# A change to a kernel

A Trainium2 kernel in Tile for eight cores. Each change is traced through the code before it is run; then its result is given, and at the end why.

## The inputs

From the reference program:

~~~python
D_MODEL = 1024
BATCH = 1
SEQ = 512
DEPTH = 1
MEM_LEN = 256
EPS = 1e-6
MIX_WIDTH = D_MODEL
ML_WIDTH = MIX_WIDTH // 2
DA_WIDTH = MIX_WIDTH - ML_WIDTH
ML_HEADS = 4
ML_HEAD_DIM = ML_WIDTH // ML_HEADS
ML_CHUNK = 64
CONV_WIDTH = 4
DA_HEADS = 4
DA_VDIM = DA_WIDTH // DA_HEADS
DA_QK_DIM = DA_VDIM // 2
Q_BLOCK = 128
CA_HEADS = 4
CA_HEAD_DIM = D_MODEL // CA_HEADS
PEER_HEADS = 8
PEER_KEYS = 128
PEER_EXPERTS = PEER_KEYS * PEER_KEYS
PEER_TOPK = 16
PEER_DKEY = 128
PEER_HALF = PEER_DKEY // 2
PEER_BLOCK = 128
IN_SPLITS = (2 * ML_WIDTH,
             ML_WIDTH,
             ML_WIDTH,
             ML_HEADS,
             ML_HEADS,
             2 * DA_HEADS * DA_QK_DIM,
             2 * DA_HEADS * DA_QK_DIM,
             DA_WIDTH)
IN_WIDTH = sum(IN_SPLITS)
SPLIT_IDX = tuple(int(c) for c in np.cumsum(IN_SPLITS)[:-1])
kernel_name = "hymba_mlstm_diffattn_peer_layer"
~~~

The reference program's inputs, by name, type and shape, before any split over the cores:

~~~text
x: bfloat16 [1, 512, 1024]
mem: bfloat16 [1, 256, 1024]
norm_mix_g: bfloat16 [1, 1024]
w_in: bfloat16 [1, 1024, 3592]
conv_w: bfloat16 [1, 4, 1024]
b_igate: bfloat16 [1, 4]
b_fgate: bfloat16 [1, 4]
ml_norm_g: bfloat16 [1, 512]
lambda_q1: bfloat16 [1, 64]
lambda_k1: bfloat16 [1, 64]
lambda_q2: bfloat16 [1, 64]
lambda_k2: bfloat16 [1, 64]
da_norm_g: bfloat16 [1, 512]
w_out: bfloat16 [1, 1024, 1024]
norm_ca_g: bfloat16 [1, 1024]
norm_mem_g: bfloat16 [1, 1024]
w_cq: bfloat16 [1, 1024, 1024]
w_ck: bfloat16 [1, 1024, 1024]
w_cv: bfloat16 [1, 1024, 1024]
w_co: bfloat16 [1, 1024, 1024]
norm_ffn_g: bfloat16 [1, 1024]
w_pq: bfloat16 [1, 1024, 1024]
sub_keys: bfloat16 [1, 8, 2, 128, 64]
peer_u: bfloat16 [1, 16384, 1024]
peer_v: bfloat16 [1, 16384, 1024]
final_norm_g: bfloat16 [1024]
~~~

## The kernel

This version passes the check below. Parts that the changes do not touch are left out, as marked.

~~~python
from contextlib import ExitStack
import numpy as np
import concourse.bass as bass
from concourse import mybir
F32 = mybir.dt.float32
BF = mybir.dt.bfloat16
U32 = mybir.dt.uint32
I32 = mybir.dt.int32
ALU = mybir.AluOpType
ACTF = mybir.ActivationFunctionType
AX = mybir.AxisListType
# ... lines 12 to 18 stand in the diff
        "peer_u": (None, ("core_a", "core_b", "hbm"), None),
        "peer_v": (None, ("core_a", "core_b", "hbm"), None),
        "w_ck": (None, None, ("core_a", "core_b", "hbm")),
        "w_cv": (None, None, ("core_a", "core_b", "hbm")),
    }
def kernel(tc, ins, outs):
    nc = tc.nc
    out = outs[0]
    pe, dve, act, pool, sp = nc.tensor, nc.vector, nc.scalar, nc.gpsimd, nc.sync
    ds = bass.ds
    es = ExitStack()
    cst = es.enter_context(tc.tile_pool(name="cst", bufs=1))
    psp = es.enter_context(tc.tile_pool(name="psp", bufs=6, space=bass.MemoryType.PSUM))
# ... lines 32 to 38 stand in the diff
        return psu.tile(list(shape), dt, name="ub")
    ident_f = cst.tile([128, 128], F32, name="ident_f")
    ident_b = cst.tile([128, 128], BF, name="ident_b")
    ident4 = cst.tile([128, 32], BF, name="ident4")
    qmask = cst.tile([128, 4], F32, name="qmask")
    ones_f = cst.tile([128, 128], F32, name="ones_f")
    mhalf = cst.tile([128, 8], F32, name="mhalf")
    iota_b = cst.tile([128, 128], BF, name="iota_b")
    iota_r = cst.tile([128, 128, 16], BF, name="iota_r")
    uT = cst.tile([128, 8, 2048], BF, name="uT")
    skT = cst.tile([128, 8, 128], BF, name="skT")
    gvec = cst.tile([128, 50], F32, name="gvec")
# ... lines 51 to 59 left out
    kvp = ca.enter_context(tc.tile_pool(name="kvp", bufs=1))
# ... lines 61 to 64 left out
    mx_ = ExitStack()
    mp = mx_.enter_context(tc.tile_pool(name="mp", bufs=1))
    order = ExitStack()
    order.enter_context(tc.manual_schedule(engines={PE_, ACT_, SP_, DVE_}))
    xt = mp.tile([128, 4, 1024], BF, name="xt")
    for j in range(0, 4, 2):
        sp.dma_start(out=xt[:, j:j + 2, :], in_=ins["x"][0, j * 128:(j + 2) * 128, :].rearrange("(j p) d -> p j d", p=128))
    pool.memset(ones_f[:], 1.0)
    pool.memset(mhalf[:], -0.5)
    pool.affine_select(ident_f[:], ones_f[:], pattern=[[-1, 128]], compare_op=ALU.is_equal, fill=0.0, base=0, channel_multiplier=1)
    pool.affine_select(ident_b[:], ones_f[:], pattern=[[-1, 128]], compare_op=ALU.is_equal, fill=0.0, base=0, channel_multiplier=1)
    pool.iota(iota_b[:], pattern=[[1, 128]], base=0, channel_multiplier=0, allow_small_or_imprecise_dtypes=True)
    up = mp.tile([128, 128], F32, name="up")
    pool.affine_select(up[:], ones_f[:], pattern=[[1, 128]], compare_op=ALU.is_ge, fill=0.0, base=0, channel_multiplier=-1)
    tri = mp.tile([128, 128], F32, name="tri")
    pool.memset(tri[:], 0.0)
    pool.affine_select(tri[:], tri[:], pattern=[[1, 128]], compare_op=ALU.is_ge, fill=1.0e30, base=0, channel_multiplier=-1)
    vrow0 = [mp.tile([8, 128], BF, name=f"vrow0{n}") for n in range(2)]
    for n, nm in enumerate(("norm_mix_g", "norm_mem_g")):
        act.dma_start(out=vrow0[n][:], in_=ins[nm][0, :].rearrange("(k p) -> k p", p=128))
    warm = mp.tile([1, 8], F32, name="warm")
    act.activation(warm[:], ones_f[0:1, 0:8], ACTF.Exp)
    pid = nc.partition_id()
    hd = pid % 4
    br = pid // 4
    wvo = mp.tile([128, 8, 256], BF, name="wvo")
    wqk = mp.tile([128, 8, 256], BF, name="wqk")
    wg = mp.tile([128, 8, 8], BF, name="wg")
    va_ = mp.tile([10, 128], BF, name="vrowa")
# ... lines 94 to 101 stand in the diff
    sp.dma_start(out=wqk[:, :, 128:256], in_=wslice(br * 1544 + pid * 128 + 512))
    sp.dma_start(out=va_[0:8, :], in_=ins["conv_w"][0].rearrange("i (c q) -> i c q", c=2)[:, :, ds(hd * 128, 128)])
    sp.dma_start(out=va_[8:9, :], in_=ins["ml_norm_g"][0:1, ds(hd * 128, 128)])
    sp.dma_start(out=va_[9:10, :], in_=ins["da_norm_g"][0:1, ds(hd * 128, 128)])
    sp.dma_start(out=wg[:], in_=ins["w_in"][0, :, 2048:2056].rearrange("(k p) c -> p k c", p=128))
    sp.dma_start(out=wvo[:, :, 0:128], in_=wslice(br * 1544 + pid * 128 + 1024))
    sp.dma_start(out=wvo[:, :, 128:256], in_=wslice(pid * 128 + 1536))
    memt = mp.tile([128, 2, 1024], BF, name="memt")
    sp.dma_start(out=memt[:], in_=ins["mem"][0].rearrange("(j p) d -> p j d", p=128))
    for n, nm in enumerate(("lambda_q1", "lambda_k1", "lambda_q2", "lambda_k2")):
        sp.dma_start(out=lamv[0:1, n, :], in_=ins[nm][0:1, :])
    for n, nm in enumerate(("norm_ca_g", "norm_ffn_g")):
        sp.dma_start(out=vrow[8 * n:8 * n + 8, :], in_=ins[nm][0, :].rearrange("(k p) -> k p", p=128))
    sp.dma_start(out=vrow[16:24, :], in_=ins["final_norm_g"][:].rearrange("(k p) -> k p", p=128))
    wkv = mp.tile([128, 8, 256], BF, name="wkv")
    sp.dma_start(out=wkv[:, :, 0:128], in_=ins["w_ck"][0].rearrange("(k p) c -> p k c", p=128))
    sp.dma_start(out=wkv[:, :, 128:256], in_=ins["w_cv"][0].rearrange("(k p) c -> p k c", p=128))
    xo = mp.tile([64, 1024], BF, name="xo")
    sp.dma_start(out=xo[:], in_=ins["x"][0, ds(pid * 64, 64), :])
    skraw = mp.tile([128, 8, 2, 64], BF, name="skraw")
# ... lines 122 to 128 stand in the diff
            sp.dma_start(out=t[:, k:k + 4, :], in_=ins[nm][0, k * 128:(k + 4) * 128, :].rearrange("(k p) c -> p k c", p=128))
        return t
    w_out = load_w("w_out")
    w_cq = load_w("w_cq")
    def u_load(e, where):
        ut = where.tile([128, 1024], BF, name="ut")
        sp.dma_start(out=ut[:], in_=ins["peer_u"][0, e * 128:(e + 1) * 128, :])
        return ut
    u_raw = {e: u_load(e, stg) for e in range(UPRE)}
    g_mix, g_mem, g_ca, g_ffn, g_fin = (gvec[:, 8 * n:8 * n + 8] for n in range(5))
    xT = mp.tile([128, 8, 512], BF, name="xT")
    qk_hl, vo_hl, kv_hl = ([uT[:, :, 256 * (2 * i + n):256 * (2 * i + n + 1)] for n in range(2)] for i in range(3))
    memT = uT[:, :, 1536:1792]
    wgf = mp.tile([128, 8, 8], F32, name="wgf")
    wg_hl = [mp.tile([128, 8, 8], BF, name=f"wg{n}") for n in range(2)]
    ss = mp.tile([128, 6], F32, name="ss")
    rs = mp.tile([128, 6], F32, name="rs")
    junk = mp.tile([128, 1024], BF, name="junk")
    junk2 = mp.tile([128, 1024], BF, name="junk2")
    va = mp.tile([128, 4, 129], F32, name="va")
    zo = mp.tile([128, 4, 128], F32, name="zo")
    gall = mp.tile([128, 4, 8], F32, name="gall")
    rbc = mp.tile([128, 768], F32, name="rbc")
    dg4 = mp.tile([128, 4, 128], F32, name="dg4")
    hout = mp.tile([128, 4, 128], F32, name="hout")
    gsel = mp.tile([128, 1], F32, name="gsel")
    sm = mp.tile([128, 64], F32, name="sm")
    nlam = mp.tile([128, 1], F32, name="nlam")
    zq = mp.tile([128, 515], F32, name="zq")
    zk = mp.tile([128, 515], F32, name="zk")
    mrow = mp.tile([1, 512], F32, name="mrow")
    pool.memset(va[:, :, 128:129], 1.0)
    def square(j):
        if j % 2 == 0:
            act.activation(junk[:], xt[:, j, :], ACTF.Square, accum_out=ss[:, j:j + 1])
        else:
# ... lines 165 to 171 stand in the diff
    def proj_vo(with_o, js):
        w = 256 if with_o else 128
        for j in js:
            ps = ubank()
            for k in range(8):
                for n, ww in enumerate(vo_hl):
                    pe.matmul(ps[:, 0:w], xT[:, k, j * 128:(j + 1) * 128], ww[:, k, 0:w], start=(k == 0 and n == 0), stop=(k == 7 and n == 1))
            act.activation(va[:, j, 0:128], ps[:, 0:128], ACTF.Copy, scale=rs[:, j:j + 1])
            if with_o:
                act.activation(zo[:, j, :], ps[:, 128:256], ACTF.Copy, scale=rs[:, j:j + 1])
    def u_tile(e, ut):
        pb = ubank([128, 1024], BF)
        for k in range(8):
            pe.transpose(pb[:, k * 128:(k + 1) * 128], ut[:, k * 128:(k + 1) * 128], ident_b[:])
        for c, cp in enumerate((act.copy, dve.tensor_copy)):
            cp(uT[:, 4 * c:4 * c + 4, e * 128:(e + 1) * 128], pb[:, 512 * c:512 * c + 512].rearrange("p (a b) -> p a b", a=4))
    def memory_k():
        ps = ubank()
        for k in range(8):
            for n, ww in enumerate(kv_hl):
                pe.matmul(ps[:, 0:256], ww[:, k, 0:128], memT[:, k, :], start=(k == 0 and n == 0), stop=(k == 7 and n == 1))
        rstd_rows(4, 2, 512)
        dve.tensor_tensor(kts[:], ps[:, 0:256], rbc[:, 512:768], ALU.mult)
    def memory_v():
        for j in range(2):
            ps = ubank()
            for k in range(8):
                for n, ww in enumerate(kv_hl):
                    pe.matmul(ps[:, 0:128], memT[:, k, j * 128:(j + 1) * 128], ww[:, k, 128:256], start=(k == 0 and n == 0), stop=(k == 7 and n == 1))
            act.activation(vs[:, 0, j, :], ps[:, 0:128], ACTF.Copy, scale=rs[:, 4 + j:5 + j])
            dve.scalar_tensor_tensor(vs[:, 1, j, :], ps[:, 0:128], rs[:, 4 + j:5 + j], vs[:, 0, j, :], ALU.mult, ALU.subtract)
    def side_work():
        pb = ubank([128, 1024], BF)
        for k in range(8):
            pe.transpose(pb[:, k * 64:(k + 1) * 64], xo[:, k * 128:(k + 1) * 128], ident_b[0:64, 0:64])
        act.copy(x_own[:], pb[:, 0:512].rearrange("p (k t) -> p k t", k=8))
        pb = ubank([128, 1024], BF)
        for k in range(8):
            pe.transpose(pb[:, k * 128:(k + 1) * 128], skraw[:, k].rearrange("p c d -> p (c d)"), ident_b[:])
        act.copy(skT[:], pb[:].rearrange("p (a b) -> p a b", a=8))
        pb = ubank([128, 1024], BF)
        pe.transpose(pb[:, 0:24], vrow[:], ident_b[0:24, 0:24])
        dve.tensor_copy(gvec[:, 16:40], pb[:, 0:24])
    def head_out(psn, scale, extra):
        for i in range(4):
            if extra is None:
# ... lines 218 to 231 stand in the diff
    square(1)
    pb = bank([128, 1024], BF)
# ... lines 234 to 245 stand in the diff
            pe.transpose(pb[:, j * 128:(j + 1) * 128], xt[:, j, k * 128:(k + 1) * 128], ident_b[:])
        (dve.tensor_copy if k else act.copy)(xT[:, k, :], pb[:, 0:512])
# ... lines 248 to 278 stand in the diff
        for k in range(8):
            for j in range(2):
                pe.transpose(pbm[k // 4][:, (k % 4) * 256 + j * 128:(k % 4) * 256 + (j + 1) * 128], memt[:, j, k * 128:(k + 1) * 128], ident_b[:])
# ... lines 282 to 293 stand in the diff
        with ExitStack() as st:
            ml = st.enter_context(tc.tile_pool(name="ml", bufs=1))
            mdg = dg4
            dm = [ml.tile([128, 512 - 128 * j], F32, name=f"dm{j}") for j in range(4)]
# ... lines 298 to 315 stand in the diff
                        for n, ww in enumerate(wg_hl):
                            pe.matmul(psg[:, 8 * j:8 * j + 8], xT[:, k, j * 128:(j + 1) * 128], ww[:, k, :], start=(k == 0 and j == 0 and n == 0), stop=(k == 7 and j == 3 and n == 1), skip_group_check=True)
                dve.tensor_tensor(gall[:], psg[:, 0:32].rearrange("p (j c) -> p j c", j=4), rs[:, 0:4].unsqueeze(2).to_broadcast([128, 4, 8]), ALU.mult)
                dve.tensor_scalar(f, gall[:, :, ds(hd + 4, 1)].rearrange("p j o -> p (j o)"), bif[:, 1:2], None, ALU.add)
# ... lines 320 to 340 stand in the diff
                zevac(1)
                dve.tensor_tensor_scan(mrow[:], ones_f[0:1, 0:1].to_broadcast([1, 512]), pr[0:1, :], 0.0, ALU.mult, ALU.max)
                conv(1)
                proj_vo(True, [0])
                pm = bank()
                pe.matmul(pm[:], ones_f[0:1, :], mrow[:], start=True, stop=True)
                pc2 = bank()
                for j in range(4):
                    pe.matmul(pc2[:, j:j + 1], mrow[0:1, j * 128:(j + 1) * 128], ones_f[0:1, 0:1], start=True, stop=True)
                tanh(1)
                dve.tensor_tensor(mdg[:], pm[:].rearrange("p (a b) -> p a b", a=4), tri[:].unsqueeze(1).to_broadcast([128, 4, 128]), ALU.add)
                fin(1)
                dve.tensor_tensor(enm, Fc, pc2[:, 0:4], ALU.add)
                act.activation(enm, enm, ACTF.Exp, scale=-1.0)
                for j in range(4):
                    if j < 3:
# ... lines 357 to 368 stand in the diff
                dn, s2 = sm[:, 32:36], sm[:, 36:40]
                u, rr = sm[:, 40:44], sm[:, 44:48]
                def chain(q):
                    dve.scalar_tensor_tensor(dn[:, q], dn[:, q], -1.0, dn[:, q], ALU.mult, ALU.max)
                    dve.tensor_tensor(dn[:, q], dn[:, q], enm[:, q], ALU.max)
                    dve.reciprocal(dn[:, q], dn[:, q])
                    dve.tensor_tensor(u[:, q], dn[:, q], dn[:, q], ALU.mult)
                    dve.tensor_tensor(u[:, q], u[:, q], s2[:, q], ALU.mult)
                    dve.tensor_scalar(u[:, q], u[:, q], 1.0 / 128, EPS, ALU.mult, ALU.add)
                    pool.tensor_tensor(rr[:, q], u[:, q], mhalf[:, q], ALU.pow)
                    dve.scalar_tensor_tensor(rr[:, q], rr[:, q], 0.5, dn[:, q], ALU.mult, ALU.mult)
                    for i in range(q.start, q.stop):
                        dve.scalar_tensor_tensor(hout[:, i, :], psn[i][:, 0:128], rr[:, i:i + 1], zo[:, i, :], ALU.mult, ALU.mult)
                for i in range(4):
                    if i == 3:
                        proj_vo(True, [3])
                        act.activation(zo[:], zo[:], ACTF.Tanh, scale=0.5)
                        dve.tensor_scalar(zo[:], zo[:], 1.0, None, ALU.add)
                        chain(slice(0, 3))
                    ps = bank()
                    psn.append(ps)
                    for j in range(i + 1):
                        pe.matmul(ps[:, 0:129], dm[j][:, (i - j) * 128:(i - j + 1) * 128], va[:, j, :], start=(j == 0), stop=(j == i))
                    act.activation(junk[:, i * 128:(i + 1) * 128], ps[:, 0:128], ACTF.Square, accum_out=s2[:, i:i + 1])
                    dve.tensor_copy(dn[:, i:i + 1], ps[:, 128:129])
                    if i == 3:
                        chain(slice(3, 4))
                memory_k()
# ... lines 397 to 459 stand in the diff
    pv = ps[:].rearrange("p (s t) -> p s t", s=8)
    act.activation(hs[:, :, 0, :], pv, ACTF.Copy, scale=gsel[:])
    dve.scalar_tensor_tensor(hs[:, :, 1, :], pv, gsel[:], hs[:, :, 0, :], ALU.mult, ALU.subtract)
    with tc.collective(replica_groups=GROUPS, shared_outs=[hr[:]], sems=1) as cc:
        (s0,) = cc.sems
        cc.remote_dma_broadcast_einops(hr[:], hs[:], remote_sem=s0, rearrange="R p S h t -> S p R h t")
        cc.wait_inc(s0, 16, acquire=[hr[:]])
    memory_v()
    side_work()
    with tc.collective(replica_groups=GROUPS, shared_outs=[ktr[:], vr[:]], sems=1) as cc:
        (s1,) = cc.sems
        i1 = cc.remote_dma_broadcast_einops(ktr[:], kts[:], remote_sem=s1, repeat="R p f -> S p R f")
# ... lines 472 to 477 stand in the diff
        u_raw[e] = u_load(e, stg2)
    w_co = load_w("w_co")
    w_pq = load_w("w_pq")
    def gemm(w, a, banks):
        where = {}
        for b, (t, ms) in enumerate(banks):
            for i, m in enumerate(ms):
                where[m] = (b, t[:, i * 64:(i + 1) * 64])
        left = [8 * len(ms) for _, ms in banks]
        def step(todo):
            for m, k in todo:
# ... lines 489 to 491 left out
                for n in range(2):
                    pe.matmul(o, w[:, k, m * 128:(m + 1) * 128], a[:, k, n, :], start=(first and n == 0), stop=(left[b] == 0 and n == 1), skip_group_check=True)
# ... lines 494 to 496 left out
    def bcg(ap, n):
        return ap.unsqueeze(2).to_broadcast([128, n, 64])
    def bct(ap, n):
        return ap.unsqueeze(1).to_broadcast([128, n, 64])
    def norm_split(xn, g, nm):
# ... lines 502 to 504 left out
        def half(c):
            q = slice(4 * c, 4 * c + 4)
            dve.tensor_tensor(t[:, q], xn[:, q], bcg(g[:, q], 4), ALU.mult)
            act.copy(a[:, q, 0, :], t[:, q])
            dve.tensor_tensor(a[:, q, 1, :], t[:, q], a[:, q, 0, :], ALU.subtract)
            act.activation(s[:, q], xn[:, q], ACTF.Square)
        return t, a, s, half
    def rstd_bc(s, nm, mul):
        ps = bank()
        for k in range(8):
            pe.matmul(ps[0:64, 0:1], s[:, k, :], ones_f[:, 0:1], start=(k == 0), stop=(k == 7))
        c = cap.tile([64, 2], F32, name="c_" + nm)
        dve.tensor_scalar(c[:, 0:1], ps[0:64, 0:1], 1.0 / 1024, EPS, ALU.mult, ALU.add)
        pool.tensor_tensor(c[:, 1:2], c[:, 0:1], mhalf[0:64, 0:1], ALU.pow)
        dg = cap.tile([64, 64], F32, name="dg_" + nm)
        dve.tensor_scalar(dg[:], ident_f[0:64, 0:64], c[:, 1:2], mul, ALU.mult, ALU.mult)
        def spread():
            ps2 = bank()
            pe.matmul(ps2[:, 0:64], ones_f[0:64, :], dg[:], start=True, stop=True)
            r = cap.tile([128, 64], F32, name="r_" + nm)
            act.copy(r[:], ps2[:, 0:64])
# ... lines 526 to 528 left out
    waiting = list(range(16))
# ... lines 530 to 533 left out
    b0, b1 = bank(), bank()
    gemm(w_out, hr, [(b0, LO), (b1, HI)])([(m, k) for m in R8 for k in R8])
    t1, a1, s1q, half1 = norm_split(x1, g_ca, "1")
    for c, b in enumerate((b0, b1)):
        dve.tensor_tensor(x1[:, 4 * c:4 * c + 4], v4(b), x_own[:, 4 * c:4 * c + 4], ALU.add)
        half1(c)
    hb = [bank(), bank()]
# ... lines 541 to 553 left out
    H4 = [slice(2 * h, 2 * h + 2) for h in range(4)]
    ps4 = []
    for h, q in enumerate(H4):
        dve.tensor_tensor(q1[:, q], hb[h // 2][:, (h % 2) * 128:(h % 2) * 128 + 128].rearrange("p (m t) -> p m t", m=2), bct(r1[:], 2), ALU.mult)
    for h, q in enumerate(H4):
        ps = bank()
        ps4.append(ps)
        for i in range(2):
            pe.matmul(ps[0:64, 0:256], q1[:, 2 * h + i, :], ktr[:, 2 * h + i, :], start=(i == 0), stop=(i == 1))
    for h, q in enumerate(H4):
        dve.tensor_reduce(cs[:, h:h + 1], ps4[h][0:64, 0:256], AX.X, ALU.max, negate=True)
        act.activation(p1[:, h, :], ps4[h][0:64, 0:256], ACTF.Exp, bias=cs[:, h:h + 1], accum_out=cs[:, 4 + h:5 + h])
    for h, q in enumerate(H4):
        dve.reciprocal(cs[:, 8 + h:9 + h], cs[:, 4 + h:5 + h])
        dve.tensor_scalar(pn[:, h, :], p1[:, h, :], cs[:, 8 + h:9 + h], None, ALU.mult)
    def p_t(h):
        pb = bank([128, 1024], BF)
        for j in range(2):
            pe.transpose(pb[:, j * 64:(j + 1) * 64], pn[:, h, j * 128:(j + 1) * 128], ident_b[0:64, 0:64])
        act.copy(pT[:, H4[h]], pb[:, 0:128].rearrange("p (j t) -> p j t", j=2))
    def p_v(h):
        q = H4[h]
        ps = bank()
# ... lines 577 to 580 left out
        act.copy(a2[:, q, 0, :], v4(ps, 2))
        dve.tensor_tensor(a2[:, q, 1, :], v4(ps, 2), a2[:, q, 0, :], ALU.subtract)
# ... lines 583 to 591 left out
    b0, b1 = bank(), bank()
    gemm(w_co, a2, [(b0, LO), (b1, HI)])([(m, k) for k in range(6) for m in R8] + [(m, k) for m in R8 for k in (6, 7)])
    t2, a3, s2q, half2 = norm_split(x2, g_ffn, "2")
    for c, b in enumerate((b0, b1)):
        dve.tensor_tensor(x2[:, 4 * c:4 * c + 4], v4(b), x1[:, 4 * c:4 * c + 4], ALU.add)
        half2(c)
    late(2)
    b0, b1 = bank(), bank()
# ... lines 600 to 606 left out
    with tc.collective(replica_groups=GROUPS, shared_outs=[xbr[:]], sems=1) as cc:
        (s2,) = cc.sems
        cc.remote_dma_broadcast_einops(xbr[:], xbs[:], remote_sem=s2, repeat="R p k t -> S p R k t")
        cc.wait_inc(s2, 16, acquire=[xbr[:]])
# ... lines 611 to 614 left out
    for c, b in enumerate((b0, b1)):
        dve.tensor_tensor(q2[:, c], v4(b), bct(r2[:], 4), ALU.mult)
        act.copy(a4v[:, c, :, 0, :], q2[:, c])
        dve.tensor_tensor(a4v[:, c, :, 1, :], q2[:, c], a4v[:, c, :, 0, :], ALU.subtract)
    order.close()
    ca.close()
    wx.close()
    pp = es.enter_context(tc.tile_pool(name="pp", bufs=1))
# ... lines 623 to 625 left out
    for q in range(4):
        dve.tensor_copy(ident4[32 * q:32 * q + 32, :], ident_b[32 * q:32 * q + 32, 32 * q:32 * q + 32])
        dve.tensor_reduce(qmask[:, q:q + 1], ident_f[:, 32 * q:32 * q + 32], AX.X, ALU.add)
# ... lines 629 to 631 left out
    def scores():
        for b in range(2):
            for c in range(2):
                ps = sc4[b, c] = bank()
# ... lines 636 to 640 left out
    def topk(b):
        tv = pp.tile([128, 2, 2, 16], F32, name=f"tv{b}")
        ti = pp.tile([128, 2, 2, 16], U32, name=f"ti{b}")
        for h in range(2):
            for c in range(2):
# ... lines 646 to 650 left out
                dve.match_replace(tmp[:], v[:, 0:8], s, NEG)
# ... lines 652 to 656 left out
        dve.tensor_tensor(cand[:], tv[:, :, 0, :].unsqueeze(3).to_broadcast(B4), tv[:, :, 1, :].unsqueeze(2).to_broadcast(B4), ALU.add)
        bv = pp.tile([128, 2, 16], F32, name="bv" + str(b))
        bj = pp.tile([128, 2, 16], U32, name="bj" + str(b))
        for h in range(2):
# ... lines 661 to 664 left out
            dve.match_replace(tmp[:], bv[:, h, 0:8], s, NEG)
# ... lines 666 to 670 left out
        dve.tensor_tensor(ge, bv[:], bv[:, :, 0:1].to_broadcast([128, 2, 16]), ALU.subtract)
        act.activation(ge, ge, ACTF.Exp)
        dve.tensor_reduce(gs[:, 0:2], ge, AX.X, ALU.add)
        dve.reciprocal(gs[:, 2:4], gs[:, 0:2])
        dve.tensor_tensor(ge, ge, gs[:, 2:4].unsqueeze(2).to_broadcast([128, 2, 16]), ALU.mult)
# ... lines 676 to 683 left out
        dve.tensor_tensor(ohf, ijf[:].unsqueeze(2).to_broadcast([128, 64, 16]), iota_b[:, 0:16].unsqueeze(1).to_broadcast([128, 64, 16]), ALU.is_equal)
        for n in range(2):
            dve.tensor_tensor(oh[:, n], oh[:, n], tif[:, :, n, :].unsqueeze(2).to_broadcast(B4), ALU.mult)
        dve.tensor_reduce(val[:, 0:2].rearrange("p n h k -> p (n h k)"), ohf, AX.X, ALU.add)
        abg = pp.tile([128, 3, 4, 32], BF, name="abg" + str(b))
        D4 = [128, 3, 4, 32]
        dve.tensor_tensor(abg[:], val[:].rearrange("p n h k -> p n (h k)").unsqueeze(2).to_broadcast(D4), qmask[:].unsqueeze(1).unsqueeze(3).to_broadcast(D4), ALU.mult)
        return abg
    def sel_t(b, abg):
        ps = bank()
# ... lines 694 to 699 left out
    def onehots(b, sel):
        res = []
        for c in range(2):
            oa = pp.tile(O2, BF, name=f"oa{c}")
            ob = pp.tile(O2, BF, name=f"ob{c}")
            def bc(n):
                return sel[:, n, 16 * c:16 * c + 16].unsqueeze(1).to_broadcast(O2)
            dve.tensor_tensor(oa[:], iota_r[:], bc(0), ALU.is_equal)
            dve.tensor_tensor(oa[:], oa[:], bc(2), ALU.mult)
            dve.tensor_tensor(ob[:], iota_r[:], bc(1), ALU.is_equal)
            res.append((oa, ob))
# ... lines 711 to 713 left out
    def gmat(gsd, b, ohs, i0, n):
        for t0 in range(4 * i0, 4 * (i0 + n), 4):
            ps = bank()
# ... lines 717 to 719 left out
            act.copy(gsd[:, :, :, t0:t0 + 4].rearrange("p s i t -> p t (s i)"), ps[:].rearrange("p (t c) -> p t c", t=4))
# ... lines 721 to 726 left out
    def experts(e):
        ps = ubank()
        for k in range(8):
            pe.matmul(ps[:], uT[:, k, e * 128:(e + 1) * 128], xbr[:, :, k, :], start=(k == 0), stop=(k == 7))
        act.activation(cf[e][:].rearrange("p r t -> p (r t)"), ps[:], ACTF.Gelu)
    def coef(b, e, eng):
        T = slice(32 * b, 32 * b + 32)
# ... lines 734 to 736 left out
    def outm(b, m):
        ps = bank()
        for e in range(16):
            pe.matmul(ps[:, 0:256], vt[:, e, m * 128:(m + 1) * 128], cf[e][:, :, 32 * b:32 * b + 32], start=(e == 0), stop=(e == 15))
        (dve.tensor_copy if b and m % 2 == 0 else act.copy)(ysd[b, m // 4][:, :, m % 4, :], ps[:, 0:256].rearrange("p (s t) -> p s t", s=8))
# ... lines 742 to 748 left out
    def add_up(b, g):
        T = slice(32 * b, 32 * b + 32)
        ps = bank()
        for r in range(8):
            pe.matmul(ps[:, 0:128], ident_b[:], yrv[b, g][:, r].rearrange("p m t -> p (m t)"), start=(r == 0), stop=(r == 7))
        q = slice(4 * g, 4 * g + 4)
        dve.tensor_tensor(x3[b][:, q], ps[:, 0:128].rearrange("p (m t) -> p m t", m=4), x2[:, q, T], ALU.add)
        act.activation(s3q[b][:, q], x3[b][:, q], ACTF.Square)
        dve.tensor_tensor(x3[b][:, q], x3[b][:, q], g_fin[:, q].unsqueeze(2).to_broadcast([128, 4, 32]), ALU.mult)
    def finish(b):
        T = slice(32 * b, 32 * b + 32)
        pst = bank()
        for k in range(8):
            pe.matmul(pst[0:32, 0:1], s3q[b][:, k, :], ones_f[:, 0:1], start=(k == 0), stop=(k == 7))
        c3 = pp.tile([32, 2], F32, name=f"c3{b}")
        dve.tensor_scalar(c3[:, 0:1], pst[0:32, 0:1], 1.0 / 1024, EPS, ALU.mult, ALU.add)
        pool.tensor_tensor(c3[:, 1:2], c3[:, 0:1], mhalf[0:32, 0:1], ALU.pow)
        fs = pp.tile([32, 1024], BF, name=f"fs{b}")
        fr = pp.tile([32, 8, 1024], BF, name="fr")
        for g in range(2):
            ps = bank()
            for k in range(4):
                pe.transpose(ps[0:32, k * 128:(k + 1) * 128], x3[b][:, g * 4 + k, :], ident_f[:])
            if g:
                act.activation(fs[:, 512:1024], ps[0:32, :], ACTF.Copy, scale=c3[:, 1:2])
# ... lines 774 to 780 left out
    with tc.manual_schedule(engines={PE_, ACT_, DVE_}):
# ... lines 782 to 837 left out
~~~

## The check

Each version is built for the chip and then run in the instruction-level simulator with its race detector on. The run must end, and the outputs must be finite and agree with the reference within bounds. A version can fail by a data race, a semaphore race, a deadlock, NaN or inf, wrong values, a read of memory that it has not written, or a refusal by the build. The simulator fills memory that was never written with NaN and refuses most reads of bytes that still belong to an earlier tile. Tile gives a tile its slot at its first write; tiles of one tag take their slots in the order in which the code first writes them, while other ready work may be reordered; a deadlock over slots is found when the kernel is built. The race detector takes semaphore waits and drains, with what follows from them, as order. Queue order serves between TensorE's matmuls and transposes, except in the row-tile case below; on another engine it does not order a compute instruction's write after an earlier compute instruction's read, whatever the distance. It also counts as data races, when nothing orders them, two engines on one PSUM bank and 32-partition quadrant, reads included; two matmuls from different row tiles of one tiling mode into one bank and quadrant; and two Pool instructions in which different Q7 cores both read or both write the same 16 partitions, the cores being counted from each operand's start partition. A wait on an engine's compute instruction covers its earlier compute instructions. Most reads of SBUF or PSUM bytes last written under another tensor's name are refused, padding included.

## Change 1, to the kernel above

~~~diff
--- before.py
+++ after.py
@@ -12,7 +12,7 @@
 PE_, ACT_, SP_, DVE_ = mybir.EngineType.PE, mybir.EngineType.Activation, mybir.EngineType.SP, mybir.EngineType.DVE
 GROUPS = [list(range(8))]
 NEG = -1.0e30
-UPRE = 8
+UPRE = 6
 EPS = 1e-6
 def input_shard_spec():
     return {
@@ -32,7 +32,7 @@
     psu = es.enter_context(tc.tile_pool(name="psu", bufs=2, space=bass.MemoryType.PSUM))
     wx = ExitStack()
     wts = wx.enter_context(tc.tile_pool(name="wts", bufs=2))
-    stg = wx.enter_context(tc.tile_pool(name="stg", bufs=8))
+    stg = wx.enter_context(tc.tile_pool(name="stg", bufs=6))
     def bank(shape=(128, 512), dt=F32):
         return psp.tile(list(shape), dt, name="bank")
     def ubank(shape=(128, 512), dt=F32):
@@ -94,8 +94,12 @@
     vrow = mp.tile([24, 128], BF, name="vrow")
     lamv = mp.tile([1, 4, 64], BF, name="lamv")
     bif = mp.tile([128, 2], BF, name="bif")
-    slope = mp.tile([128, 1], F32, name="slope")
-    slopes = nc.inline_tensor(np.array([[2.0 ** (-2 * (h % 4 + 1))] for h in range(8)], np.float32), name="slopes_tab")
+    brow_f = mp.tile([2, 512], F32, name="brow_f")
+    brow = mp.tile([2, 512], BF, name="brow")
+    ones_b = mp.tile([2, 128], BF, name="ones_b")
+    mask_b = mp.tile([128, 128], BF, name="mask_b")
+    pos = np.arange(512)
+    btab = nc.inline_tensor(np.stack([np.stack([pos // 128 * 128, pos % 128]) * 2.0 ** (-2 * (h % 4 + 1)) for h in range(8)]).reshape(16, 512).astype(np.float32), name="bias_tab")
     def wslice(off):
         return ins["w_in"][0, :, ds(off, 128)].rearrange("(k p) c -> p k c", p=128)
     sp.dma_start(out=wqk[:, :, 0:128], in_=wslice(br * 1544 + pid * 128))
@@ -122,7 +126,10 @@
     sp.dma_start(out=skraw[:], in_=ins["sub_keys"][0].rearrange("h c n d -> n h c d"))
     pool.dma_start(out=bif[:, 0:1], in_=ins["b_igate"][0:1, ds(hd, 1)].to_broadcast([128, 1]))
     pool.dma_start(out=bif[:, 1:2], in_=ins["b_fgate"][0:1, ds(hd, 1)].to_broadcast([128, 1]))
-    pool.dma_start(out=slope[:], in_=slopes[ds(pid, 1), :].to_broadcast([128, 1]))
+    pool.dma_start(out=brow_f[:], in_=btab[ds(pid * 2, 2), :])
+    pool.memset(ones_b[:], 1.0)
+    pool.memset(mask_b[:], 0.0)
+    pool.affine_select(mask_b[:], mask_b[:], pattern=[[-1, 128]], compare_op=ALU.is_ge, fill=NEG, base=0, channel_multiplier=1)
     def load_w(nm, where=wts):
         t = where.tile([128, 8, 1024], BF, name="w")
         for k in range(0, 8, 4):
@@ -165,7 +172,7 @@
             dve.scalar_tensor_tensor(junk2[:], xt[:, j, :], 1.0, xt[:, j, :], ALU.mult, ALU.mult, accum_out=ss[:, j:j + 1])
     def rstd_rows(j0, n, c0):
         D = [128, n, 128]
-        pool.tensor_tensor(dg4[:, 0:n], ident_f[:].unsqueeze(1).to_broadcast(D), rs[:, j0:j0 + n].unsqueeze(2).to_broadcast(D), ALU.mult)
+        dve.tensor_tensor(dg4[:, 0:n], ident_f[:].unsqueeze(1).to_broadcast(D), rs[:, j0:j0 + n].unsqueeze(2).to_broadcast(D), ALU.mult)
         ps = bank()
         pe.matmul(ps[:, 0:128 * n], ones_f[:], dg4[:, 0:n].rearrange("p a b -> p (a b)"), start=True, stop=True)
         act.copy(rbc[:, c0:c0 + 128 * n], ps[:, 0:128 * n])
@@ -218,14 +225,16 @@
                 act.activation(hout[:, i, :], psn[i], ACTF.Copy, scale=scale[:, i:i + 1])
             else:
                 dve.scalar_tensor_tensor(hout[:, i, :], psn[i], scale[:, i:i + 1], extra[:, i, :], ALU.mult, ALU.mult)
-    kvf = mp.tile([128, 4, 256], F32, name="kvf")
+    fbuf = [mp.tile([128, 1024], F32, name=f"fold{n}") for n in range(2)]
+    fcount = []
     psqk = [ubank(), ubank()]
-    def qk(c, ks):
+    def qk(c, ks, n=None):
         for k in ks:
-            for n, ww in enumerate(qk_hl):
-                pe.matmul(psqk[c][:], ww[:, k, 128 * c:128 * c + 128], xT[:, k, :], start=(k == 0 and n == 0), stop=(k == 7 and n == 1))
-    def zevac(c):
-        dve.tensor_tensor((zq, zk)[c][:, 3:515], psqk[c][:], rbc[:, 0:512], ALU.mult)
+            for nn, ww in enumerate(qk_hl):
+                if n in (None, nn):
+                    pe.matmul(psqk[c][:], ww[:, k, 128 * c:128 * c + 128], xT[:, k, :], start=(k == 0 and nn == 0), stop=(k == 7 and nn == 1))
+    def zevac(c, mul=1.0):
+        dve.scalar_tensor_tensor((zq, zk)[c][:, 3:515], psqk[c][:], mul, rbc[:, 0:512], ALU.mult, ALU.mult)
     pool.memset(zq[:, 0:3], 0.0)
     pool.memset(zk[:, 0:3], 0.0)
     square(0)
@@ -234,12 +243,17 @@
     pe.transpose(pb[:, 0:8], vrow0[0][:], ident_b[0:8, 0:8])
     dve.tensor_copy(gvec[:, 0:8], pb[:, 0:8])
     square(3)
-    def w_hi(w, hl, g, c0, c1):
-        for k in range(8):
-            act.activation(hl[0][:, k, c0:c1], w[:, k, c0:c1], ACTF.Copy, scale=g[:, k:k + 1])
-    def w_lo(w, hl, g, c0, c1):
-        for k in range(8):
-            dve.scalar_tensor_tensor(hl[1][:, k, c0:c1], w[:, k, c0:c1], g[:, k:k + 1], hl[0][:, k, c0:c1], ALU.mult, ALU.subtract)
+    def fold(w, hl, g, ks, cs_, hi, lo):
+        n, c = len(ks), cs_.stop - cs_.start
+        kq = slice(ks[0], ks[-1] + 1)
+        t = fbuf[len(fcount) % 2][:, 0:n * c].rearrange("p (a b) -> p a b", a=n)
+        fcount.append(0)
+        pool.tensor_tensor(t, w[:, kq, cs_], g[:, kq].unsqueeze(2).to_broadcast([128, n, c]), ALU.mult)
+        if hi is not None:
+            hi(hl[0][:, kq, cs_], t)
+        else:
+            pool.tensor_copy(hl[0][:, kq, cs_], t)
+        return lambda: lo.tensor_tensor(hl[1][:, kq, cs_], t, hl[0][:, kq, cs_], ALU.subtract)
     for k in range(8):
         pb = bank([128, 1024], BF)
         for j in range(4):
@@ -248,31 +262,30 @@
     square(2)
     dve.tensor_scalar(ss[:, 0:4], ss[:, 0:4], 1.0 / 1024, EPS, ALU.mult, ALU.add)
     pool.tensor_tensor(rs[:, 0:4], ss[:, 0:4], mhalf[:, 0:4], ALU.pow)
-    w_hi(wqk, qk_hl, g_mix, 0, 128)
-    w_lo(wqk, qk_hl, g_mix, 0, 128)
-    qk(0, range(6))
-    dve.tensor_tensor(wgf[:], wg[:], g_mix.unsqueeze(2).to_broadcast([128, 8, 8]), ALU.mult)
-    dve.tensor_copy(wg_hl[0][:], wgf[:])
-    dve.tensor_tensor(wg_hl[1][:], wgf[:], wg_hl[0][:], ALU.subtract)
-    rstd_rows(0, 4, 0)
-    pb = bank([128, 1024], BF)
-    pe.transpose(pb[:, 0:10], va_[:], ident_b[0:10, 0:10])
-    pe.transpose(pb[:, 16:24], vrow0[1][:], ident_b[0:8, 0:8])
-    qk(0, [6, 7])
-    dve.tensor_copy(gvec[:, 40:50], pb[:, 0:10])
-    dve.tensor_copy(gvec[:, 8:16], pb[:, 16:24])
-    w_hi(wqk, qk_hl, g_mix, 128, 256)
-    w_lo(wqk, qk_hl, g_mix, 128, 256)
+    QC, KC, ALLC = slice(0, 128), slice(128, 256), slice(0, 256)
+    for q in (range(0, 4), range(4, 8)):
+        fold(wqk, qk_hl, g_mix, q, QC, act.copy, dve)()
+    for q in (range(0, 4), range(4, 8)):
+        for n in range(2):
+            qk(0, q, n)
+        if q[0] == 0:
+            rstd_rows(0, 4, 0)
+            dve.tensor_tensor(wgf[:], wg[:], g_mix.unsqueeze(2).to_broadcast([128, 8, 8]), ALU.mult)
+            dve.tensor_copy(wg_hl[0][:], wgf[:])
+            dve.tensor_tensor(wg_hl[1][:], wgf[:], wg_hl[0][:], ALU.subtract)
+            pb = bank([128, 1024], BF)
+            pe.transpose(pb[:, 0:10], va_[:], ident_b[0:10, 0:10])
+            pe.transpose(pb[:, 16:24], vrow0[1][:], ident_b[0:8, 0:8])
+            dve.tensor_copy(gvec[:, 40:50], pb[:, 0:10])
+            dve.tensor_copy(gvec[:, 8:16], pb[:, 16:24])
+    fold(wqk, qk_hl, g_mix, range(8), KC, act.copy, dve)()
     zevac(0)
-    w_hi(wvo, vo_hl, g_mix, 0, 256)
-    for q in (range(0, 4), range(4, 8)):
-        kq = slice(q[0], q[0] + 4)
-        for k in q:
-            pool.tensor_scalar(kvf[:, k % 4, :], wkv[:, k, :], g_mem[:, k:k + 1], None, ALU.mult)
-        pool.tensor_copy(kv_hl[0][:, kq], kvf[:])
-        pool.tensor_tensor(kv_hl[1][:, kq], kvf[:], kv_hl[0][:, kq], ALU.subtract)
+    vl = [fold(wvo, vo_hl, g_mix, q, ALLC, act.copy, dve) for q in (range(0, 4), range(4, 8))]
     f, t0, t1, lf = sm[:, 0:4], sm[:, 4:8], sm[:, 8:12], sm[:, 12:16]
     Fc, av, enm = sm[:, 16:20], sm[:, 20:24], sm[:, 24:28]
+    def kv_fold():
+        for q in (range(0, 4), range(4, 8)):
+            fold(wkv, kv_hl, g_mem, q, ALLC, None, pool)()
     pbm = []
     def mem_t(new):
         pbm[:] = [new([128, 1024], BF) for _ in range(2)]
@@ -282,12 +295,12 @@
     def mem_ev(engs):
         for c, cp in enumerate(engs):
             cp(memT[:, 4 * c:4 * c + 4, :], pbm[c][:].rearrange("p (a b) -> p a b", a=4))
-    def mem_rs():
+    def mem_sq():
         for j in range(2):
             act.activation(junk[:], memt[:, j, :], ACTF.Square, accum_out=ss[:, 4 + j:5 + j])
+    def mem_rs():
         dve.tensor_scalar(ss[:, 4:6], ss[:, 4:6], 1.0 / 1024, EPS, ALU.mult, ALU.add)
         pool.tensor_tensor(rs[:, 4:6], ss[:, 4:6], mhalf[:, 4:6], ALU.pow)
-    pool.iota(iota_r[:], pattern=[[1, 128], [0, 16]], base=0, channel_multiplier=0, allow_small_or_imprecise_dtypes=True)
     order.close()
     order.enter_context(tc.manual_schedule(engines={PE_}))
     with tc.If(pid < 4) as cmp:
@@ -298,18 +311,20 @@
             th = [ml.tile([128, 512], F32, name="th" + n) for n in "qk"]
             cv = [ml.tile([128, 512], F32, name="cv"), hout[:].rearrange("p a b -> p (a b)")]
             sc = 0.25 * 128.0 ** -0.5
-            def conv(n):
+            def conv(n, taps=range(4)):
                 z, c = (zq, zk)[n], 40 + n
                 a = cv[n]
-                dve.tensor_scalar(a[:], z[:, 0:512], gvec[:, c:c + 1], None, ALU.mult)
-                for i in range(1, 4):
+                for i in taps:
+                    if i == 0:
+                        dve.tensor_scalar(a[:], z[:, 0:512], gvec[:, c:c + 1], None, ALU.mult)
+                        continue
                     dve.scalar_tensor_tensor(a[:], z[:, i:i + 512], gvec[:, c + 2 * i:c + 2 * i + 1], a[:], ALU.mult, ALU.add)
             def tanh(n):
                 act.activation(th[n][:], cv[n][:], ACTF.Tanh, scale=0.5)
             def fin(n):
                 dve.scalar_tensor_tensor(th[n][:], th[n][:], 1.0, cv[n][:], ALU.add, ALU.mult)
             with tc.manual_schedule(engines={ACT_, DVE_, PE_}):
-                conv(0)
+                conv(0, [0, 1])
                 psg = bank()
                 for k in range(8):
                     for j in range(4):
@@ -320,21 +335,24 @@
                 dve.scalar_tensor_tensor(t0, f, -1.0, f, ALU.mult, ALU.max)
                 act.activation(t0, t0, ACTF.Exp, scale=-1.0)
                 act.activation(t1, t0, ACTF.Ln, bias=1.0)
-                qk(1, range(0, 4))
+                qk(1, range(0, 5))
+                conv(0, [2, 3])
                 dve.tensor_copy(gsel[:], gvec[:, 48:49])
-                w_lo(wvo, vo_hl, g_mix, 0, 256)
+                vl[0]()
                 dve.scalar_tensor_tensor(lf, f, 0.0, t1, ALU.min, ALU.subtract)
                 pc = bank()
                 pe.matmul(pc[:, 0:4], up[:], lf, start=True, stop=True)
                 pe.matmul(pc[:, 4:8], ones_f[:], lf, start=True, stop=True)
                 tanh(0)
-                mem_rs()
+                mem_sq()
                 dve.tensor_tensor_scan(t0, ones_f[:, 0:4], pc[:, 4:8], 0.0, ALU.mult, ALU.add)
                 dve.tensor_tensor(t0, t0, pc[:, 4:8], ALU.subtract)
                 dve.tensor_tensor(Fc, t0, pc[:, 0:4], ALU.add)
                 dve.scalar_tensor_tensor(av, gall[:, :, ds(hd, 1)].rearrange("p j o -> p (j o)"), bif[:, 0:1], Fc, ALU.add, ALU.subtract)
+                vl[1]()
+                kv_fold()
                 fin(0)
-                qk(1, range(4, 8))
+                qk(1, range(5, 8))
                 pr = bank()
                 for j in range(4):
                     pe.matmul(pr[0:1, j * 128:(j + 1) * 128], av[:, j:j + 1], ident_f[:], start=True, stop=True)
@@ -357,12 +375,13 @@
                         act.activation(dm[j][:, 128:], pm[:, 128 * (j + 1):512], ACTF.Exp, bias=av[:, j:j + 1], scale=-1.0)
                     act.activation(dm[j][:, 0:128], mdg[:, j, :], ACTF.Exp, bias=av[:, j:j + 1], scale=-1.0)
                 proj_vo(True, [1])
+                mem_t(bank)
+                mem_rs()
                 for j in range(4):
                     w = 512 - 128 * j
                     ps = bank()
                     pe.matmul(ps[:, 0:w], th[1][:, j * 128:(j + 1) * 128], th[0][:, j * 128:512], start=True, stop=True)
                     dve.scalar_tensor_tensor(dm[j][:], ps[:, 0:w], sc, dm[j][:], ALU.mult, ALU.mult)
-                mem_t(ubank)
                 mem_ev((act.copy, act.copy))
                 proj_vo(True, [2])
                 psn = []
@@ -397,63 +416,97 @@
     with cmp.Else():
         with ExitStack() as st:
             da = st.enter_context(tc.tile_pool(name="da", bufs=1))
-            qk(1, range(8))
-            w_lo(wvo, vo_hl, g_mix, 0, 128)
-            mem_rs()
-            zevac(1)
-            dve.tensor_scalar(gsel[:], gvec[:, 49:50], 0.8, None, ALU.mult)
-            lt = da.tile([1, 2, 64], F32, name="lt")
-            lr = da.tile([1, 4], F32, name="lr")
-            lamv2 = lamv[:].rearrange("p (a b) d -> p a b d", b=2)
-            dve.tensor_tensor(lt[:], lamv2[:, :, 0, :], lamv2[:, :, 1, :], ALU.mult)
-            dve.tensor_reduce(lr[:, 0:2], lt[:], AX.X, ALU.add)
-            act.activation(lr[:, 0:2], lr[:, 0:2], ACTF.Exp)
-            dve.tensor_tensor(lr[:, 2:3], lr[:, 1:2], lr[:, 0:1], ALU.subtract)
-            dve.tensor_scalar(lr[:, 3:4], lr[:, 2:3], -0.2, None, ALU.add)
-            ps = bank()
-            pe.matmul(ps[:, 0:1], ones_f[0:1, :], lr[:, 3:4], start=True, stop=True)
-            dve.tensor_copy(nlam[:], ps[:, 0:1])
-            rel = da.tile([128, 512], F32, name="rel")
-            pool.iota(rel[:], pattern=[[1, 512]], base=-384, channel_multiplier=-1, allow_small_or_imprecise_dtypes=True)
-            dve.tensor_scalar(rel[:], rel[:], slope[:], None, ALU.mult)
-            pool.affine_select(rel[:], rel[:], pattern=[[-1, 512]], compare_op=ALU.is_ge, fill=NEG, base=384, channel_multiplier=1)
-            pt = [[da.tile([128, 128 * (i + 1)], F32, name=f"pt{c}{i}") for i in range(4)] for c in range(2)]
-            proj_vo(False, [0, 1])
-            for i in range(3, -1, -1):
-                w = 128 * (i + 1)
-                if i == 0:
-                    proj_vo(False, [2, 3])
-                for c in range(2):
-                    ps = bank()
-                    pe.matmul(ps[:, 0:w], zq[c * 64:c * 64 + 64, 3 + i * 128:3 + (i + 1) * 128], zk[c * 64:c * 64 + 64, 3:3 + w], start=True, stop=True)
-                    o = c * 4 + i
-                    p = pt[c][i]
-                    dve.scalar_tensor_tensor(p[:], ps[:, 0:w], 0.125, rel[:, 384 - 128 * i:512], ALU.mult, ALU.add)
-                    dve.tensor_reduce(sm[:, o:o + 1], p[:], AX.X, ALU.max, negate=True)
-                    act.activation(p[:], p[:], ACTF.Exp, bias=sm[:, o:o + 1], accum_out=sm[:, 8 + o:9 + o])
+            with tc.manual_schedule(engines={ACT_, DVE_, PE_}):
+                dve.tensor_copy(brow[:], brow_f[:])
+                dve.tensor_scalar(gsel[:], gvec[:, 49:50], 0.8, None, ALU.mult)
+                lt = da.tile([1, 2, 64], F32, name="lt")
+                lr = da.tile([1, 4], F32, name="lr")
+                lamv2 = lamv[:].rearrange("p (a b) d -> p a b d", b=2)
+                dve.tensor_tensor(lt[:], lamv2[:, :, 0, :], lamv2[:, :, 1, :], ALU.mult)
+                dve.tensor_reduce(lr[:, 0:2], lt[:], AX.X, ALU.add)
+                act.activation(lr[:, 0:2], lr[:, 0:2], ACTF.Exp)
+                dve.tensor_tensor(lr[:, 2:3], lr[:, 1:2], lr[:, 0:1], ALU.subtract)
+                dve.tensor_scalar(lr[:, 3:4], lr[:, 2:3], -0.2, None, ALU.add)
+                vl[0]()
+                vl[1]()
+                kv_fold()
+                qk(1, range(8))
+                zevac(1, 0.125)
+                ps = bank()
+                pe.matmul(ps[:, 0:1], ones_f[0:1, :], lr[:, 3:4], start=True, stop=True)
+                dve.tensor_copy(nlam[:], ps[:, 0:1])
+                proj_vo(False, [0])
+                pt = [[da.tile([128, 128 * (i + 1)], F32, name=f"pt{c}{i}") for i in range(4)] for c in range(2)]
+                at = pt[1]
+                s2, rr, e0, cc_ = sm[:, 36:40], sm[:, 44:48], sm[:, 48:52], sm[:, 20:24]
+                sc_ = {}
+                def score(i):
+                    w = 128 * (i + 1)
+                    for c in range(2):
+                        ps = sc_[c, i] = bank()
+                        pe.matmul(ps[:, 0:w], zq[c * 64:c * 64 + 64, 3 + i * 128:3 + (i + 1) * 128], zk[c * 64:c * 64 + 64, 3:3 + w], start=True, stop=False, skip_group_check=True)
+                        pe.matmul(ps[:, i * 128:w], ident_b[:], mask_b[:], start=False, stop=False, skip_group_check=True)
+                        pe.matmul(ps[:, 0:w], ones_b[:], brow[:, 0:w], start=False, stop=True, skip_group_check=True)
+                def soft(i):
+                    w = 128 * (i + 1)
+                    for c in range(2):
+                        o = c * 4 + i
+                        dve.tensor_reduce(sm[:, o:o + 1], sc_[c, i][:, 0:w], AX.X, ALU.max, negate=True)
+                        act.activation(pt[c][i][:], sc_[c, i][:, 0:w], ACTF.Exp, bias=sm[:, o:o + 1], accum_out=sm[:, 8 + o:9 + o])
+                def mix(i):
+                    o = 4 + i
                     dve.reciprocal(sm[:, 16 + o:17 + o], sm[:, 8 + o:9 + o])
-                dve.tensor_scalar(sm[:, 20 + i:21 + i], sm[:, 20 + i:21 + i], nlam[:], None, ALU.mult)
-                act.activation(pt[0][i][:], pt[0][i][:], ACTF.Copy, scale=sm[:, 16 + i:17 + i])
-                dve.scalar_tensor_tensor(pt[0][i][:], pt[1][i][:], sm[:, 20 + i:21 + i], pt[0][i][:], ALU.mult, ALU.add)
-            mem_t(ubank)
-            mem_ev((act.copy, dve.tensor_copy))
-            at = pt[1]
-            psn = []
-            s2, rr = sm[:, 36:40], sm[:, 44:48]
-            for i in range(3, -1, -1):
-                ps = bank()
-                for j in range(i + 1):
-                    pe.transpose(ps[:, j * 128:(j + 1) * 128], pt[0][i][:, j * 128:(j + 1) * 128], ident_f[:])
-                act.copy(at[i][:], ps[:, 0:128 * (i + 1)])
-                ps = bank()
-                psn.append(ps[:, 0:128])
-                for j in range(i + 1):
-                    pe.matmul(ps[:, 0:128], at[i][:, j * 128:(j + 1) * 128], va[:, j, 0:128], start=(j == 0), stop=(j == i))
-                act.activation(junk[:, i * 128:(i + 1) * 128], ps[:, 0:128], ACTF.Square, accum_out=s2[:, i:i + 1])
-            dve.tensor_scalar(s2, s2, 1.0 / 128, EPS, ALU.mult, ALU.add)
-            pool.tensor_tensor(rr, s2, mhalf[:, 0:4], ALU.pow)
-            head_out(psn[::-1], rr, None)
-            memory_k()
+                    dve.scalar_tensor_tensor(cc_[:, i:i + 1], cc_[:, i:i + 1], nlam[:], sm[:, 8 + i:9 + i], ALU.mult, ALU.mult)
+                    dve.scalar_tensor_tensor(pt[0][i][:], pt[1][i][:], cc_[:, i:i + 1], pt[0][i][:], ALU.mult, ALU.add)
+                psn = {}
+                def tr(i, cp):
+                    ps = ubank()
+                    for j in range(i + 1):
+                        pe.transpose(ps[:, j * 128:(j + 1) * 128], pt[0][i][:, j * 128:(j + 1) * 128], ident_f[:])
+                    cp(at[i][:], ps[:, 0:128 * (i + 1)])
+                def pv(i):
+                    ps = psn[i] = bank()
+                    for j in range(i + 1):
+                        pe.matmul(ps[:, 0:128], at[i][:, j * 128:(j + 1) * 128], va[:, j, 0:128], start=(j == 0), stop=(j == i))
+                    act.activation(junk[:, i * 128:(i + 1) * 128], ps[:, 0:128], ACTF.Square, accum_out=s2[:, i:i + 1])
+                def chain(a, b):
+                    q = slice(a, b)
+                    dve.scalar_tensor_tensor(s2[:, q], s2[:, q], 1.0 / 128, e0[:, q], ALU.mult, ALU.add)
+                    pool.tensor_tensor(rr[:, q], s2[:, q], mhalf[:, q], ALU.pow)
+                    for i in range(a, b):
+                        act.activation(hout[:, i, :], psn[i][:, 0:128], ACTF.Copy, scale=rr[:, i:i + 1])
+                score(3)
+                soft(3)
+                score(2)
+                proj_vo(False, [1])
+                soft(2)
+                mix(3)
+                score(1)
+                proj_vo(False, [2])
+                soft(1)
+                mix(2)
+                score(0)
+                proj_vo(False, [3])
+                tr(3, act.copy)
+                soft(0)
+                mix(1)
+                tr(2, act.copy)
+                pv(3)
+                mix(0)
+                tr(1, dve.tensor_copy)
+                pv(2)
+                dve.tensor_tensor(e0, sm[:, 8:12], sm[:, 8:12], ALU.mult)
+                dve.tensor_scalar(e0, e0, EPS, None, ALU.mult)
+                tr(0, dve.tensor_copy)
+                pv(1)
+                chain(1, 4)
+                pv(0)
+                chain(0, 1)
+                mem_sq()
+                mem_rs()
+                mem_t(ubank)
+                mem_ev((act.copy, dve.tensor_copy))
+                memory_k()
     ps = bank()
     for i in range(4):
         pe.transpose(ps[:, i * 128:(i + 1) * 128], hout[:, i, :], ident_f[:])
@@ -472,6 +525,7 @@
         i2 = cc.remote_dma_broadcast_einops(vr[:].rearrange("p r a b c -> p r (a b c)"), vs[:].rearrange("p a b c -> p (a b c)"), remote_sem=s1, repeat="R p f -> S p R f")
         cc.wait_inc(s1, 32, acquire=[ktr[:], vr[:]])
     mx_.close()
+    pool.iota(iota_r[:], pattern=[[1, 128], [0, 16]], base=0, channel_multiplier=0, allow_small_or_imprecise_dtypes=True)
     stg2 = ca.enter_context(tc.tile_pool(name="stg2", bufs=8))
     cap = ca.enter_context(tc.tile_pool(name="cap", bufs=1))
     for e in range(UPRE, 16):
~~~

### Trace

1. Diff inventory.
   - `UPRE` and `stg` go from 8 to 6.
   - `slope` is replaced by `brow_f`, `brow`, `ones_b`, `mask_b`, and a [16,512] table loaded at `pid * 2`.
   - `rstd_rows` builds `dg4` on DVE instead of Pool.
   - `kvf` becomes two `fbuf` tiles. `w_hi`/`w_lo` become `fold`, with deferred lows in `vl`. `qk` gets a half selector and `zevac` a factor.
   - `mem_rs` is split into `mem_sq` and `mem_rs`. `iota_r` moves after `mx_.close()`.
   - The If arm reorders `conv`, `qk(1, ...)` and the folds, and takes `mem_t` from tag `bank`.
   - The Else arm is rewritten under a manual order of ACT, DVE and PE.

2. Staging tiles. `u_load(e, stg)` now makes 6 tiles in 6 slots. `range(UPRE, 16)` makes 10 in the 8 slots of `stg2`, so e=14 and e=15 wait for readers of e=6 and e=7. Could that block SP? At this point the order context is `engines={PE_}`, so SP is not pinned and the `w_co` and `w_pq` loads, of tag "w", may pass. The calls that drain `waiting = list(range(16))` are left out; if they go upward, PE transposes 6 before 14. No cycle shows in the printed lines.

3. Bias table. Shape (8,2,512) reshaped to (16,512) puts head h in rows 2h and 2h+1; pid 7 reads 14 to 15, within bounds. The first row holds {0,128,256,384}, the second 0..127, each times a power of two, so the bf16 copy is exact. The old bias was slope·(k−q): `base=-384` with the slice from 384−128i gives k−(128i+p). The new one is slope·k. The difference is constant per row and goes out with the row maximum, so exponentials and sums are unchanged.

4. Mask. `affine_select` keeps 0 where p−c ≥ 0, else −1e30. `ident_b.T @ mask_b` puts row q, column k on `ps[:, i * 128:w]`, the diagonal block, always 128 wide. Products 0·(−1e30) are zero and −1e30 is finite in bf16. Every row keeps its diagonal, so the maximum is finite.

5. Score accumulation. The first matmul has `start=True` over 0:w and sets all bits there; the next two accumulate. For c=1 the first sits on rows 64 to 127, the bias matmul on rows 0 to 1, in one bank. Is that a row-tile race? K=64, K=128 and K=2 are not one tiling mode, and the race needs different row tiles of one mode. The two c values use separate banks. The scale 0.125 comes from `zevac(1, 0.125)`; the If arm uses 1.0. `zevac` has one PSUM input, which VectorE permits.

6. `fold`. Sizes: QC 4·128=512, KC 8·128=1024, ALLC 4·256=1024; all fit `fbuf`. Buffers: QC 0, 1; KC 0; `vl` 1, 0; `kv_fold` in the If arm 1, 0, and in Else (counts 7, 8) 1, 0. `vl[0]()` and `vl[1]()` are called before `kv_fold()` in both arms, so the high-precision `t` is read before Pool overwrites it. Lambda variables are locals of each call. `g_mem` is written by `dve.tensor_copy(gvec[:, 8:16], ...)` before its use. All Pool operands start at partition 0 and are in SBUF.

7. First manual order. PE runs `qk(0, 0..3, 0)`, then n=1, then the `rstd_rows` matmul, transposes, then k=4..7. Start is k=0, nn=0; stop is k=7, nn=1: each fires once. DVE does both QC lows, then `dg4`; ACT does both highs before the `rbc` copy. The lows need only ACT highs and Pool products issued earlier. `zevac(0)` needs `rbc` and qk's end, both independent of later DVE work. No wait runs backward.

8. If arm. `conv(0, [0, 1])` then `[2, 3]` keeps the tap order and finishes before `tanh(0)`. `qk(1, 0..4)` and `5..7` form one group, and `zevac(1)` follows. Both `psu` slots are held by `psqk` until then; `proj_vo` comes after. `mem_t(bank)` adds two tiles between `pc2` and the four score banks. With four scores that is six live at most. Scores are drained by DVE directly and `pbm` by ACT straight after, before the four `psn` banks. `mem_rs` reads `ss[:, 4:6]` that ACT wrote in `mem_sq`. `dg4` (as `mdg`) is read by the exps long before `memory_k` rewrites it.

9. Else arm, banks. `nlam` takes one bank and is copied at once. Scores 3, 2, 1 take six; the sixth takes the `nlam` slot. `score(0)` needs `soft(3)`, already queued on DVE and ACT. `pv(3)` and `pv(2)` take score 2's pair, `pv(1)` and `pv(0)` score 1's; `soft(2)` and `soft(1)` precede those. `memory_k` takes score 0's. In `soft`, the ACT read waits for DVE's maximum through `bias`, so bank reads are ordered.

10. Else arm, `psu`. `proj_vo` tiles are drained by ACT, `tr(3)` and `tr(2)` by ACT, `tr(1)` and `tr(0)` by DVE, then `mem_t` takes two. ACT: `tr(3)` copy, `soft(0)` exps, `tr(2)` copy, squares. The exps need DVE maxima, which follow `mix(2)`, which needs only earlier exps. DVE's `chain(1, 4)` needs the `pv(1)` square, which needs `at[1]` copied by DVE earlier. The last DVE chain needs `pv(0)`'s square, queued after ACT's first head copies, which need only the earlier chain and Pool. No cycle.

11. Else arm, numbers. `sm` columns: maxima 0..7, sums 8..15, `cc_` 20..23, `s2` 36..39, `rr` 44..47, `e0` 48..51; none overlap. `cc_` becomes (1/sum1)·nlam·sum0, so `pt[0]` holds sum0 times the wanted mix. `e0` is EPS·sum0², so `rr` cancels sum0 exactly in the norm. `at = pt[1]` is overwritten by `tr(i)` only after `mix(i)`, on which the transpose depends.

12. Remaining. The later names `pv` and `s2` are rebound only after the last call of the closures. `iota_r` is written before `onehots` reads it. Space: `mp` grows about 7.5 KiB, `stg` gives back 4 KiB, `da` loses `rel`; the total cannot be formed as pools are left out.

13. Nothing printed leads to a failure. The riskiest new access is the three-matmul accumulation with mixed row extents into one bank, closed by the differing tiling modes and the single `start=True`. The next is the ten tiles in `stg2`, closed by `engines={PE_}`, though the draining lines are unseen. A pass is forecast.

Verdict before the run: it passes the check (chance of passing: 78 in 100).

### Result

The version passed the check.

## Why change 1 passed

A near version deadlocked:

~~~text
concourse.bass_interp.DeadlockException: Deadlock detected!
Tile fold_449 (needed by I-450, InstTensorTensor from kernel.py::249) is waiting for a slot of tag 'fold' (without tag= or offset=, a tile's tag is its name) of pool 'fp' (bufs=2); all of that tag's slots are held by fold_355, fold_358.
If the tiles on a line above must be live at the same time, raise bufs= for their tag or give some of them another tag.
Core 0, ins I-451, InstTensorCopy from kernel.py::253 deadlocked waiting for instruction I-450, InstTensorTensor from kernel.py::249 to complete in instruction I-451
[cut]
~~~

From that version to this one (the hunks that bear on the fault; one other is left out):

~~~diff
--- before.py
+++ after.py
@@ -226,5 +226,6 @@
             else:
                 dve.scalar_tensor_tensor(hout[:, i, :], psn[i], scale[:, i:i + 1], extra[:, i, :], ALU.mult, ALU.mult)
-    fp = mx_.enter_context(tc.tile_pool(name="fp", bufs=2))
+    fbuf = [mp.tile([128, 1024], F32, name=f"fold{n}") for n in range(2)]
+    fcount = []
     psqk = [ubank(), ubank()]
     def qk(c, ks, n=None):
@@ -246,11 +247,12 @@
         n, c = len(ks), cs_.stop - cs_.start
         kq = slice(ks[0], ks[-1] + 1)
-        t = fp.tile([128, n, c], F32, name="fold")
-        pool.tensor_tensor(t[:], w[:, kq, cs_], g[:, kq].unsqueeze(2).to_broadcast([128, n, c]), ALU.mult)
+        t = fbuf[len(fcount) % 2][:, 0:n * c].rearrange("p (a b) -> p a b", a=n)
+        fcount.append(0)
+        pool.tensor_tensor(t, w[:, kq, cs_], g[:, kq].unsqueeze(2).to_broadcast([128, n, c]), ALU.mult)
         if hi is not None:
-            hi(hl[0][:, kq, cs_], t[:])
+            hi(hl[0][:, kq, cs_], t)
         else:
-            pool.tensor_copy(hl[0][:, kq, cs_], t[:])
-        return lambda: lo.tensor_tensor(hl[1][:, kq, cs_], t[:], hl[0][:, kq, cs_], ALU.subtract)
+            pool.tensor_copy(hl[0][:, kq, cs_], t)
+        return lambda: lo.tensor_tensor(hl[1][:, kq, cs_], t, hl[0][:, kq, cs_], ALU.subtract)
     for k in range(8):
         pb = bank([128, 1024], BF)
@@ -334,5 +336,4 @@
                 act.activation(t0, t0, ACTF.Exp, scale=-1.0)
                 act.activation(t1, t0, ACTF.Ln, bias=1.0)
-                kv_fold()
                 qk(1, range(0, 5))
                 conv(0, [2, 3])
@@ -350,4 +351,5 @@
                 dve.scalar_tensor_tensor(av, gall[:, :, ds(hd, 1)].rearrange("p j o -> p (j o)"), bif[:, 0:1], Fc, ALU.add, ALU.subtract)
                 vl[1]()
+                kv_fold()
                 fin(0)
                 qk(1, range(5, 8))
@@ -416,5 +418,4 @@
             da = st.enter_context(tc.tile_pool(name="da", bufs=1))
             with tc.manual_schedule(engines={ACT_, DVE_, PE_}):
-                kv_fold()
                 dve.tensor_copy(brow[:], brow_f[:])
                 dve.tensor_scalar(gsel[:], gvec[:, 49:50], 0.8, None, ALU.mult)
@@ -429,4 +430,5 @@
                 vl[0]()
                 vl[1]()
+                kv_fold()
                 qk(1, range(8))
                 zevac(1, 0.125)
~~~

The easiest place to break is the staging storage of `fold`. Each call puts an F32 product there, and `vl` leaves the last read of two of them, by the low half, until `vl[0]()` and `vl[1]()` run inside an arm.

In the near version these were tiles of tag 'fold' with `bufs=2`, and `kv_fold()` stood before `vl[0]()` in both arms. The message has fold_449 waiting while fold_355 and fold_358 hold both slots; they are the two `vl` tiles, since the QC and KC lows are called at once and only the `vl` lows were still to read. Two slots cannot hold a third live product: this rule comes from the message.

In Tile a tile's release depends on all its accessors. Each `vl` tile is read in both arms, so even a later `kv_fold()` might have met held slots; that is not run alone.

This version takes storage that is not given back between `fold` calls, `fbuf`, picked by `len(fcount) % 2`. The calls take 0, 1 (QC), 0 (KC), 1, 0 (`vl`), then 1, 0 in the If arm and 1, 0 in the Else arm. Slots no longer matter, but `kv_fold()` overwrites the very bytes that the `vl` lows read. With `kv_fold()` after `vl[1]()` in both arms, the reads are traced first and Tile orders Pool's overwrite behind them. `fbuf` with the old call order is not run; the lows would likely subtract from memory-weight products.

The trace in hindsight. The forecast was right. Step 6 decided it: its counts recompute, and `vl[0]()`, `vl[1]()` do precede `kv_fold()` in both arms. It treated only the overwrite and did not mention the slot deadlock that fixed buffers avoid.

Step 8 is false in "Both `psu` slots are held by `psqk` until then": `psqk[0]` is last read by `zevac(0)`, before `with tc.If(pid < 4)`, so only `psqk[1]` is still in use up to `zevac(1)`.

The other counts hold, among them 7.5 KiB of growth in `mp` (11.5 added, 4 removed).

Step 2 rested on left-out lines, and step 12 could not form the space total; the pass settles both for the build and simulator. Step 5's tiling-mode answer is settled there only, not on the chip.

To carry over. When a helper returns a deferred read of a rotating buffer, count the calls up to that read, in every arm, and for a pool tile that is read in both arms also the calls after it in the arms, since its release depends on all its accessors: a pool tag with too few slots can deadlock, and a fixed buffer needs the deferred read traced before the next overwrite.
